# A change to a kernel

A Trainium2 kernel in raw Bass. Each change is traced through the code before it is run; then its result is given, and at the end why.

## The inputs

From the reference program:

~~~python
D_MODEL = 1024
BATCH = 1
SEQ = 256
DEPTH = 2
HEAD_DIM = 64
N_HEADS_A = D_MODEL // (2 * HEAD_DIM)
N_HEADS_B = D_MODEL // (2 * HEAD_DIM)
N_HEADS_C = D_MODEL // (2 * HEAD_DIM)
A_WIDTH = N_HEADS_A * HEAD_DIM
B_WIDTH = N_HEADS_B * HEAD_DIM
HYB_IN = 3 * A_WIDTH + 3 * B_WIDTH + N_HEADS_B
DIFF_QK = 2 * N_HEADS_C * HEAD_DIM
DIFF_V = N_HEADS_C * 2 * HEAD_DIM
D_FF = 2816
CONV_WIDTH = 3
ROPE_THETA = 10000.0
DILATED_PATTERNS = ((128, 1), (512, 4), (2048, 16))
BLOCK_Q = 128
NORM_EPS = 1e-6
SUBLN_EPS = 1e-5
N_EVEN = (DEPTH + 1) // 2
N_ODD = DEPTH // 2
CHUNK = 64
Q_BLOCK = 128
EPS = 1e-6
A_HEADS = 8
A_NOPE = 64
A_ROPE = 32
A_VDIM = 64
A_QLORA = 256
A_KVLORA = 128
B_HEADS = 4
B_DIM = 64
POOL_WINDOWS = (2, 4, 8, 16)
POOL_CH = 64
A_WIDTH_2 = A_HEADS * A_VDIM
B_WIDTH_2 = B_HEADS * B_DIM
C_WIDTH = len(POOL_WINDOWS) * POOL_CH
D_MIX = A_WIDTH_2 + B_WIDTH_2 + C_WIDTH
A_IN = A_QLORA + A_KVLORA + A_ROPE
B_IN = 3 * B_WIDTH_2
D_IN = A_IN + B_IN + C_WIDTH
def setup_inputs(seed=0):
    out = dict(first_inputs(seed))
    for name, value in second_inputs(seed + 1).items():
        if name != "x":
            out[name + "_2"] = value
    return out
def setup_inputs(seed=0):
    import zlib
    import numpy as np
    out = dict(_drawn_inputs(seed))
    spreads = {}
    factors = {'q_norm_g_2': 5.3,
     'kv_norm_g_2': 3.049,
     'final_g_2': 21.821,
     'pool_scale_2': 2.824,
     'b_group_2': 15.222}
    for name, (base, spread) in spreads.items():
        noise = np.random.default_rng([zlib.crc32(name.encode()), seed]).standard_normal(out[name].shape)
        drawn = base * np.exp(spread * noise) if base else spread * noise
        out[name] = __import__('jax').numpy.asarray(drawn.astype(out[name].dtype))
    for name, factor in factors.items():
        out[name] = (out[name] * factor).astype(out[name].dtype)
    return out
~~~

## The kernel

This version passes the check below. Parts that the changes do not touch are left out, as marked.

~~~python
import math
import numpy as np
import concourse.bass as bass
from concourse import mybir
from contextlib import ExitStack
F32 = mybir.dt.float32
F32R = mybir.dt.float32r
ALU = mybir.AluOpType
ACT = mybir.ActivationFunctionType
AX = mybir.AxisListType
P = 128
S = 256
NT = S // P
D = 1024
KT = D // P
# ... lines 16 to 21 left out
EG = NE // NG
# ... lines 23 to 35 left out
C_HYB = 1
C_HYB_OUT = C_HYB + 12
C_FFN = [C_HYB_OUT + 4, 0]
C_DIFF = C_FFN[0] + 3 * NFB
C_DIFF_OUT = C_DIFF + 12
# ... lines 41 to 47 left out
S_LAYER = [C_LAYER[0], C_LAYER[0] + C_MOE]
# ... lines 49 to 51 left out
CAP = 64
NPAIR = NE // 2
# ... lines 54 to 80 left out
    at, out = 0, {}
# ... lines 82 to 85 left out
SMALL, SMALL_N = _columns([
# ... lines 87 to 89 left out
CONST, CONST_N = _columns([
    ("ident", P), ("ones", P), ("minus_half", 16), ("upper", P), ("dilated", 384), ("causal", 384), ("chunked", 384),
    ("strict", 384), ("cos_q", NT * HD), ("sin_q", NT * HD), ("cos_k", NT * HD), ("sin_k", NT * HD),
    ("cos_m", NT * 32), ("sin_m", NT * 32), ("pool", 4 * 384), ("iota", 8), ("iota64", 8),
    ("inv_c", 4),
    ("before", P), ("slot", P), ("chunk_of", 24)])
MLA_BANKS = (2, 0)
# ... lines 97 to 107 stand in the diff
def build(nc, x, stream, router, small, const, fgain, out):
    es = ExitStack()
    with es:
        def sb(name, shape, dt=F32):
            return es.enter_context(nc.sbuf_tensor(name, shape, dt))
# ... lines 113 to 120 left out
        tok = sb("tok", [P, NT, D])
        xh_at = -(-nc.sbuf_base // 32) * 32
        xh = sb("x_high", [P, KT, S], F32R)
        xl = sb("x_low", [P, KT, S], F32R)
# ... lines 125 to 143 left out
        den = sb("den", [P, 16, NT])
        rden = sb("rden", [P, 16, NT])
# ... lines 146 to 169 left out
        gain_sub = sb("gain_sub", [P, 1])
        lamb = sb("lam", [P, 8])
# ... lines 172 to 209 left out
        router_wh, router_wl = (sb(f"router_{n}", [P, KT * (NG + NE)], F32R) for n in ("high", "low"))
# ... lines 211 to 213 left out
        B = [es.enter_context(nc.psum_tensor(f"bank{i}", [P, 512], F32)) for i in range(8)]
# ... lines 215 to 219 left out
        ssq_ready, rstd_ready, tok_ready = map(sem, ("ssq_ready", "rstd_ready", "tok_ready"))
        pool_step = sem("pool_step")
        t_done, t_high, t_low = map(sem, ("t_done", "t_high_ready", "t_low_ready"))
        h_ready, bank_done = sem("h_ready"), sem("bank_done")
        dve_step, act_step = sem("dve_step"), sem("act_step")
# ... lines 225 to 227 left out
        s_done, nm_ready, p_ready, p_tr, pT_ready, pv_done, o_done = map(sem, (
# ... lines 229 to 235 left out
        head_normed = sem("heads_normed")
# ... lines 237 to 258 left out
        def cs(name, a=0, b=None):
            lo, hi = CONST[name]
            return con[:, lo + a:hi if b is None else lo + b]
        def ps(name, a=0, b=None):
            lo, hi = SMALL[name]
            return sml[:, lo + a:hi if b is None else lo + b]
        ident = cs("ident")
        @block.sync
        def _(sync):
# ... lines 268 to 320 left out
            for l in range(LAYERS):
                last = S_LAYER[l] + C_MOE - 1
# ... lines 323 to 332 left out
        def _(pool):
            step = [0]
            def link(ins):
                step[0] += 1
                ins.then_inc(pool_step, 1)
                pool.wait_ge(pool_step, step[0])
# ... lines 339 to 352 left out
            for j in range(8):
                pool.wait_ge(hss_ready, j + 1)
                cols = slice(2 * j, 2 * j + 2)
                link(nc.gpsimd.tensor_scalar(msq[:, cols], hss[:, cols], 1.0 / P, SUB_EPS, ALU.mult, ALU.add))
                nc.gpsimd.tensor_tensor(hrs[:, cols], msq[:, cols], cs("minus_half", 0, 2), ALU.pow).then_inc(hrs_ready, 1)
                if j < 7:
                    pool.wait_ge(hrs_ready, j + 1)
                    o = tok[:, :, j * P:(j + 1) * P]
                    nc.gpsimd.tensor_tensor(o, o, hrs[:, cols].unsqueeze(2).broadcast_to([P, NT, P]), ALU.mult)\
                        .then_inc(head_normed, 1)
            rms(True)
            rms()
            for l in range(LAYERS):
# ... lines 366 to 371 left out
                link(nc.gpsimd.tensor_scalar(msq[:, 4:8], msq[:, 0:4], 1.0, EPS, ALU.mult, ALU.add))
# ... lines 373 to 375 left out
                with pool.If(pool.value_load(route_i[0:1, 0:1], min_val=0, max_val=1)):
                    for e in range(NE):
                        pool.wait_ge(over_turn[l], 3 + 12 * e if e else 1)
                        for j, c in enumerate((expert_up(l, e), expert_up(l, e) + 1, expert_down(l, e))):
# ... lines 380 to 382 left out
        def _(act):
            step = [0]
            norm = [0]
            def link(ins):
                step[0] += 1
                ins.then_inc(act_step, 1)
                act.wait_ge(act_step, step[0])
            def split(c, off=0):
# ... lines 391 to 396 left out
                for half in range(2):
                    cols = slice(half * n, half * n + n)
                    act.wait_ge(half_in[u][half], (off + c // RING) * 16 + 16)
                    nc.scalar.activation(wh[:, u, cols], raw[:, u, cols], ACT.Copy).then_inc(w_high, 1)
            def rms(additions, by_half=False):
                for i, (t, half) in enumerate(HALVES[by_half]):
                    if additions:
                        act.wait_ge(h_ready, 4 * (additions - 1) + i + 1)
                    elif half == 0:
                        act.wait_ge(x_in[t], 16)
# ... lines 407 to 417 stand in the diff
            def one(k):
                return cs("ones", 0, 1)
            def qkT_copy(n, dst, tile, rows=P):
                for t in range(NT):
                    act.wait_ge(qk_tr, 2 * n + t + 1)
                    nc.scalar.activation(dst[0:rows, tile:tile + 4, t * P:(t + 1) * P],
                                         B[6 + t][0:rows, :].rearrange("p (a s) -> p a s", a=4), ACT.Copy)\
                        .then_inc(qkT_ready, 1)
            def copy_v(c, banks, at, src=None):
                act.wait_ge(chunk_used, c + 1)
                for t in range(NT):
                    nc.scalar.activation(v[:, t, at:at + 512], B[banks + t][:, :], ACT.Copy).then_inc(v_ready, 1)
            def softmaxes(first, heads, between=None):
                for a in heads:
                    if a >= 2:
                        act.wait_ge(p_tr, first + a - 1)
                    for t, lo, hi in ((0, 0, 128), (1, 128, 384)):
                        act.wait_ge(nm_ready, 2 * (first + a) + t + 1)
                        ins = nc.scalar.activation(pr[:, a % 2, lo:hi], sm[:, a % 2, lo:hi], ACT.Exp,
                                                   bias=nmax[:, a, t:t + 1], scale=-1.0,
                                                   accum_out=den[:, a, t:t + 1])
                    ins.then_inc(p_ready, 1)
                    if between is not None:
                        between(a)
            def head_squares(a):
                if a % 2 and a >= 3:
                    j = (a - 3) // 2
                    act.wait_ge(o_done, 16 + 2 * j + 2)
                    for t in range(NT):
                        ins = nc.scalar.activation(gate[:, t, j % 2 * P:(j % 2 + 1) * P],
                                                   tok[:, t, j * P:(j + 1) * P], ACT.Square,
# ... lines 449 to 465 left out
            def glu(l):
                c0 = C_FFN[l]
                nc_b, nc_w = SMALL["conv_b"][0] + l * FT, SMALL["conv_w"][0] + l * 3 * FT
                def tile(f, fi, u, c, off, lookahead):
# ... lines 470 to 474 left out
                    nc.scalar.activation(conv[:, u, :], B[4 + u][:, 0:S], ACT.Identity, bias=bcol,
                                         scale=wcol).then_inc(conv_init, 1)
# ... lines 477 to 480 left out
                def high_part(fi, u, buf, free):
                    act.wait_ge(hid_ready, fi + 1)
                    if free is not None:
                        act.wait_ge(chunk_used, free)
                    nc.scalar.activation(gh[:, buf, u, :], hid[:, u, :], ACT.Copy).then_inc(g_high, 1)
# ... lines 486 to 503 left out
            def moe(l):
# ... lines 505 to 512 left out
                def spread_copy(q):
                    act.wait_ge(spread_done, q0 + q + 1)
                    turned = B[1 if q else 2][:, 0:NT * (P + 2 * NE)].rearrange("p (t n) -> p t n", t=NT)
                    nc.scalar.activation(spread[:, q % 3, :, :], turned[:, :, 0:P], ACT.Copy).then_inc(spread_ready, 1)
# ... lines 517 to 521 left out
                for p in range(NPAIR):
# ... lines 523 to 530 left out
                    nc.scalar.activation(hidT[:, :, :], B[0][:, 0:2 * P].rearrange("p (k s) -> p k s", k=2), ACT.Copy)\
# ... lines 532 to 534 left out
                    for half in range(2 * (p % 2)):
# ... lines 536 to 539 left out
                        nc.scalar.activation(ys_high[:, half * 512:(half + 1) * 512], B[2 + half][:, :], ACT.Copy)\
# ... lines 541 to 543 left out
                with act.If(overflow):
                    turn_is = over_turn[l]
                    act.wait_ge(turn_is, 2)
                    for k in range(KT):
                        ins = nc.scalar.activation(xg[0][:, k, :], B[k // 2][:, (k % 2) * S:(k % 2 + 1) * S], ACT.Copy,
                                                   scale=ps("norm2_g", l * KT + k, l * KT + k + 1))
                    ins.then_inc(turn_is, 1)
                    with act.Fori(0, NE) as e:
                        for t in range(NT):
# ... lines 553 to 555 left out
                            nc.scalar.activation(hidT[:, :, :], B[1][:, 0:2 * P].rearrange("p (k s) -> p k s", k=2), ACT.Copy)\
# ... lines 557 to 564 left out
            high(T_L0, xh, lambda k: ps("attn_g", k, k + 1), 0)
# ... lines 566 to 575 left out
            high(T_L0O, xh, one, C_HYB_OUT)
            plain(C_HYB_OUT, 3)
            rms(1, True)
            high(T_F0, xh, lambda k: ps("ffn_g", k, k + 1), C_FFN[0])
            split(C_FFN[0] - 1 + AHEAD)
            glu(0)
            rms(2)
            high(T_L1, xh, lambda k: ps("attn_g", KT + k, KT + k + 1), C_DIFF)
            act.wait_ge(lam_sum, 1)
# ... lines 585 to 592 stand in the diff
            split(C_FFN[1] - 1 + AHEAD)
            glu(1)
            rms(4)
            for l in range(LAYERS):
                c0 = S_LAYER[l]
                rms(5 + 2 * l)
                high(t_layer(l, 0), xh, lambda k: ps("norm1_g", l * KT + k, l * KT + k + 1), c0)
                plain(c0, 2)
                act.wait_ge(chunk_used, c0 + 2)
                for t in range(NT):
                    for j, (a, b) in enumerate(((0, 256), (256, 384))):
# ... lines 604 to 607 left out
                high(t_layer(l, 1), ch, lambda k: ps("c_g", l * 3 + k, l * 3 + k + 1), c0)
# ... lines 609 to 612 left out
                def stick(function, first, n, ready, done, x, **kw):
                    for i in range(first, first + n):
                        act.wait_ge(ready, 4 * l + i + 1)
                        nc.scalar.activation(x[:, i, :], x[:, i, :], function, **kw).then_inc(done, 1)
                def mla_plain(i, at, with_v):
# ... lines 618 to 620 left out
                    for t in range(NT):
                        src = B[first + t][:, 0:512 if with_v else 384].rearrange("p (a d) -> p a d", a=4)
                        if with_v:
                            nc.scalar.activation(v[:, t, 256 * (i % 2):256 * (i % 2) + 256].rearrange("p (a d) -> p a d", a=4),
                                                 src[:, :, HD:2 * HD], ACT.Copy).then_inc(v_ready, 1)
                        nc.scalar.activation(mla_tok[i % 2][:, t, :].rearrange("p (a d) -> p a d", a=4)[:, :, 0:HD],
                                             src[:, :, 0:HD], ACT.Copy).then_inc(mla_q_copied, 1)
# ... lines 628 to 640 left out
                def other_mixers(a):
                    if a == 2:
                        act.wait_ge(pool_d, l + 1)
                        for j in range(2):
                            ins = nc.scalar.activation(dT[:, 2 * j:2 * j + 2, :],
                                                       B[6 + j][0:HD, :].rearrange("p (g s) -> p g s", g=2), ACT.Copy)
# ... lines 647 to 650 left out
                high(t_layer(l, 2), xh, one, c0 + C_OUT2)
# ... lines 652 to 654 left out
                nc.scalar.activation(router_wh[:, :], router_raw, ACT.Copy).then_inc(router_high, 1)
                plain(c0 + C_OUT2, 2)
                rms(6 + 2 * l, True)
                high(t_layer(l, 3), xh, lambda k: ps("norm2_g", l * KT + k, l * KT + k + 1), c0 + C_MOE)
                for t in range(NT):
                    nc.scalar.activation(tok_high[:, t, :], tok[:, t, :], ACT.Copy).then_inc(tok_high_ready, 1)
# ... lines 661 to 665 left out
        def _(dve):
            step = [0]
            tt, ts, stt = nc.vector.tensor_tensor, nc.vector.tensor_scalar, nc.vector.scalar_tensor_tensor
            def link(ins):
                step[0] += 1
                ins.then_inc(dve_step, 1)
                dve.wait_ge(dve_step, step[0])
# ... lines 673 to 683 left out
                    split(c + AHEAD)
            def normed(n):
                dve.wait_ge(rstd_ready, 2 * n + 1)
                ts(tok[:, 0, :], h[:, 0, :], rstd[:, 0:1], None, ALU.mult).then_inc(tok_ready, 1)
                dve.wait_ge(rstd_ready, 2 * n + 2)
# ... lines 689 to 696 stand in the diff
                        ALU.mult, ALU.subtract).then_inc(t_low, 1)
            def one(k):
                return cs("ones", 0, 1)
            def rope(n, c, banks, cos, sin):
                dve.wait_ge(chunk_used, c + 1)
                for t in range(NT):
                    src = B[banks + t][:, :].rearrange("p (a d) -> p a d", a=8)
                    co = cs(cos, t * HD, (t + 1) * HD).unsqueeze(1).broadcast_to([P, 8, HD])
# ... lines 705 to 712 left out
                    tt(qk_tok[:, t, :], rope_a[:, t, :], rope_b[:, t, :], ALU.add).then_inc(qk_tok_ready, 1)
            def scaled(n, c, banks, parts):
                dve.wait_ge(chunk_used, c + 1)
                for t in range(NT):
                    dve.wait_ge(qk_tr, 2 * (n - 1) + t + 1)
                    for a, b, f in parts:
                        ins = ts(qk_tok[:, t, a:b], B[banks + t][:, a:b], f, None, ALU.mult)
                    ins.then_inc(qk_tok_ready, 1)
            def attention(first, n, masks, scale, dv, diff, between=None, score_bank=0, turned_bank=6, score_banks=2):
                def scores(a):
                    dve.wait_ge(s_done, first + a + 1)
                    if a >= 2:
                        dve.wait_ge(p_ready, first + a - 1)
                    for t, lo, hi in ((0, 0, 128), (1, 128, 384)):
                        nc.vector.tensor_tensor_reduce(
                            sm[:, a % 2, lo:hi], B[score_bank + a % score_banks][:, lo:hi], masks(a)[:, lo:hi], -scale, 3e38,
# ... lines 729 to 744 stand in the diff
                    dve.wait_ge(dve_step, scale_step[a])
                    dve.wait_ge(pv_done, first + a + 1)
                    z = B[4 + a // 2 % 2][:, 0:4 * dv]
                    if not diff:
                        r = rden[:, a - 1:a + 1, :].rearrange("p j t -> p t j").unsqueeze(3).broadcast_to([P, NT, 2, dv])
                        o = tok[:, :, (a - 1) * dv:(a + 1) * dv].rearrange("p t (j d) -> p t j d", j=2)
                        tt(o, z.rearrange("p (t j d) -> p t j d", t=NT, j=2), r, ALU.mult).then_inc(o_done, 2)
                        return
                    r = rden[:, a - 1:a + 1, :].unsqueeze(3).broadcast_to([P, 2, NT, dv])
                    both = conv.rearrange("p j (t d) -> p j t d", t=NT)
# ... lines 755 to 761 stand in the diff
                    scores(1)
                def rest():
                    probs(0)
# ... lines 765 to 773 stand in the diff
                return start, rest
            def last_head_norm():
                dve.wait_ge(hrs_ready, 8)
                for t in range(NT):
                    o = tok[:, t, 7 * P:8 * P]
                    ins = ts(o, o, hrs[:, 14 + t:15 + t], None, ALU.mult)
                dve.wait_ge(head_normed, 7)
                ins.then_inc(tok_ready, 2)
            banks_read = [0]
            def add_bank(t, half, c):
                if c is None:
                    banks_read[0] += 1
                    dve.wait_ge(bank_done, banks_read[0])
# ... lines 787 to 789 left out
                tt(h[:, t, cols], h[:, t, cols], B[2 * half + t][:, :], ALU.add).then_inc(h_ready, 1)
            def out_projection(c0, more=True):
                split(c0 + AHEAD)
                split(c0 + 1 + AHEAD)
                for half in range(2):
                    add_bank(0, half, None)
                    add_bank(1, half, c0 + 2 * half + 1)
                    if half == 0 and more:
                        split(c0 + 2 + AHEAD)
            def glu(l):
                c0 = C_FFN[l]
                cw = SMALL["conv_w"][0] + l * 3 * FT
                def tile(f, fi, u, buf):
# ... lines 803 to 805 left out
                    stt(conv[:, u, 1:S], B[4 + u][:, 0:S - 1], w1, conv[:, u, 1:S], ALU.mult, ALU.add)\
                        .then_inc(conv_ready, 1)
                    dve.wait_ge(conv_ready, fi * 2 + 1)
                    stt(conv[:, u, 2:S], B[4 + u][:, 0:S - 2], w0, conv[:, u, 2:S], ALU.mult, ALU.add)\
# ... lines 810 to 831 left out
            def route(l):
# ... lines 833 to 845 left out
                def token_low(t):
                    dve.wait_ge(tok_high_ready, NT * l + t + 1)
                    tt(tok_low[:, t, :], tok[:, t, :], tok_high[:, t, :].bitcast(F32), ALU.subtract).then_inc(tok_low_ready, 1)
# ... lines 849 to 852 left out
                ts(rT, B[0][0:n, 0:S], bias, None, ALU.add).then_inc(r_biased, 1)
# ... lines 854 to 869 left out
                both = rw[:, 10:18:7, 0:NT * EG].rearrange("p j (t e x) -> p t e j x", t=NT, x=2)
# ... lines 871 to 902 left out
            def moe(l):
                p0, q0 = l * NPAIR, l * NQUAD
                def slots_odd(g, j, bank):
                    dve.wait_ge(gx_done, 4 * (l * NG + g) + j + 1)
                    gain = ps("norm2_g", l * KT + 2 * j, l * KT + 2 * j + 2).unsqueeze(2).broadcast_to([P, 2, 4 * CAP])
# ... lines 908 to 917 left out
                def add():
# ... lines 919 to 935 left out
                for p in range(NPAIR):
# ... lines 937 to 939 left out
                    stt(m_hidden[:, :], m_gate[:, :], comb[:, p:p + 1], B[0][:, DE:2 * DE], ALU.mult, ALU.mult).then_inc(m_hid, 1)
# ... lines 941 to 969 left out
            def gained(n, ready):
                dve.wait_ge(fg_in, 16 * ready)
                for t in range(NT):
                    dve.wait_ge(rstd_ready, 2 * n + t + 1)
                    stt(h[:, t, :], h[:, t, :], rstd[:, t:t + 1], fg[:, :], ALU.mult, ALU.mult).then_inc(h_ready, 2)
# ... lines 975 to 988 left out
            ts(gain_sub[:, :], ps("subln"), 1.0 - LAM_INIT, None, ALU.mult).then_inc(lam_sum, 1)
            dve.wait_ge(const_in, 16)
            dve.wait_ge(f_z, 1)
            stt(f_w[1], f_w[0], -1.0, f_w[0], ALU.mult, ALU.min).then_inc(f_neg, 1)
            link(ts(f_w[4], f_w[0], -1.0, 0.0, ALU.mult, ALU.max))
            dve.wait_ge(f_ln, 1)
            dve.wait_ge(f_neg, 1)
            link(tt(f_w[5], f_w[4], f_w[3], ALU.add))
            link(nc.vector.memset(f_w[2], 1.0))
            nc.vector.tensor_tensor_scan(f_w[4], f_w[2], f_w[5], 0.0, ALU.mult, ALU.add)\
                .then_inc(negc_ready, 1)
            def forget_masks(first):
                for i in range(first, first + 4):
# ... lines 1002 to 1004 left out
                    tt(forget_mask[i][:, 0:P], rows[:, 0:P], cs("causal", 0, P), ALU.add)
                    tt(forget_mask[i][:, P:384], rows, cs("causal", P, 384), ALU.add).then_inc(fmask_ready, 1)
            def projections(c0, qk_first, kinds, start, between=None):
                for g in range(6):
# ... lines 1009 to 1013 left out
                    if between is not None and g in (2, 3):
# ... lines 1015 to 1029 left out
            nc.vector.engine_nop().then_inc(tok_ready, 2)
            low(T_L0O, xl, xh, one)
            out_projection(C_HYB_OUT)
            normed(1)
            low(T_F0, xl, xh, lambda k: ps("ffn_g", k, k + 1))
            split(C_FFN[0] - 1 + AHEAD)
            glu(0)
            normed(2)
            low(T_L1, xl, xh, lambda k: ps("attn_g", KT + k, KT + k + 1))
            dve.wait_ge(lam_exp, 1)
            link(tt(lamb[:, 5:6], lamb[:, 3:4], lamb[:, 2:3], ALU.subtract))
            link(ts(lamb[:, 6:7], lamb[:, 5:6], -LAM_INIT, None, ALU.add))
# ... lines 1042 to 1049 stand in the diff
            split(C_FFN[1] - 1 + AHEAD)
            glu(1)
            gained(4, 1)
            for l in range(LAYERS):
                c0 = S_LAYER[l]
# ... lines 1055 to 1060 left out
                low(t_layer(l, 0), xl, xh, lambda k: ps("norm1_g", l * KT + k, l * KT + k + 1))
                plain(c0, 4)
                dve.wait_ge(c_rstd_ready, l + 1)
                for t in range(NT):
                    ts(c_tok[:, t, 0:256], B[t][:, 0:256], crs[:, 2 * t:2 * t + 1], None, ALU.mult)
                    ts(c_tok[:, t, 256:384], B[t][:, 256:384], crs[:, 2 * t + 1:2 * t + 2], None, ALU.mult)
# ... lines 1067 to 1070 left out
                    tt(kr_tok[:, t, :], rope_a[:, t, 0:32], rope_b[:, t, 0:32], ALU.add).then_inc(c_tok_ready, 1)
                scaled(n, c0 + 3, 2, [(0, 256, HD ** -0.5), (256, 512, 1.0)])
                low(t_layer(l, 1), cl, ch, lambda k: ps("c_g", l * 3 + k, l * 3 + k + 1))
                def stick_masked(first):
                    for i in range(first, first + 2):
                        dve.wait_ge(z_done, 4 * l + i + 1)
                        link(tt(zm[:, i, :], B[4 + i % 2][:, 0:384], cs("strict"), ALU.add))
                        stt(sw[:, i, :], zm[:, i, :], -1.0, zm[:, i, :], ALU.mult, ALU.min).then_inc(na_ready, 1)
                def mla_rotated(i):
                    first = MLA_BANKS[i]
                    for t in range(NT):
# ... lines 1082 to 1090 left out
                        tt(mla_tok[i][:, t, :].rearrange("p (a d) -> p a d", a=4)[:, :, 64:96], a, b, ALU.add)\
# ... lines 1092 to 1108 left out
                for i in range(4):
                    dve.wait_ge(ln_ready, 4 * l + i + 1)
                    stt(sw[:, i, :], zm[:, i, :], 0.0, sw[:, i, :], ALU.max, ALU.add).then_inc(sp_ready, 1)
# ... lines 1112 to 1115 left out
                def other_outputs(a):
                    if a == 6:
                        dve.wait_ge(pool_y, l + 1)
                        scale = ps("pool_scale", l * 256, l * 256 + 256).unsqueeze(1).broadcast_to([P, NT, 256])
# ... lines 1120 to 1125 left out
                nc.vector.engine_nop().then_inc(tok_ready, 2)
# ... lines 1127 to 1137 left out
        def _(pe):
# ... lines 1139 to 1145 left out
            def group(c0, n, banks, width, q=None, done=None):
                kt = KT // n
                for j in range(n):
                    u = (c0 + j) % RING
                    for t in range(NT):
                        for kk in range(kt):
                            k = j * kt + kk
                            if t == 0 and kk % (kt // 2) == 0:
                                low_half(c0 + j, kk // (kt // 2))
                            if q is not None and t == 0:
                                pe.wait_ge(t_low, T_BASE[q] + k + 1)
                            ins = product(banks[t], xh[:, k, t * P:(t + 1) * P], xl[:, k, t * P:(t + 1) * P],
                                          wh[:, u, kk * width:(kk + 1) * width], wl[:, u, kk * width:(kk + 1) * width],
                                          k == 0, k == KT - 1)
                        if done is not None and j == n - 1 and t < NT - 1:
                            ins.then_inc(done, 1)
                    ins.then_inc(chunk_used, 1)
                    yield j
            def narrow(high, low, width, o, q):
                for k in range(KT):
                    lo = k * width
                    pe.wait_ge(t_low, T_BASE[q] + k + 1)
                    ins = product(o[0:width, 0:S], high[:, lo:lo + width], low[:, lo:lo + width], xh[:, k, :], xl[:, k, :],
                                  k == 0, k == KT - 1)
                return ins
            def run(steps):
                for _ in steps:
                    pass
            def normed_transposes(q):
                n = toks[0]
                toks[0] += 3
                pe.wait_ge(tok_ready, n + 1)
                for t in range(NT):
                    for b in range(4):
                        if t and b % 2 == 0:
                            pe.wait_ge(tok_ready, n + 2 + b // 2)
                        first = 4 * (b // 2) + b % 2
                        for k in (first, first + 2):
                            at = t_place(k)[1] * S + t * P
                            ins = nc.tensor.transpose(B[4 + b][:, at:at + P], tok[:, t, k * P:(k + 1) * P], ident)
                        if t:
                            ins.then_inc(t_done, 1)
            def transposes(q, src, need, nk=KT, sem=None):
                pe.wait_ge(tok_ready if sem is None else sem, need)
                for b in range(T_BANKS[q]):
                    for k in (k for k in range(nk) if t_place(k)[0] == b):
                        for t in range(NT):
# ... lines 1193 to 1198 stand in the diff
                for t in range(NT):
                    pe.wait_ge(qk_tok_ready, 2 * n + t + 1)
                    if n:
                        pe.wait_ge(qkT_ready, 2 * (n - 1) + t + 1)
                    for j in range(4):
                        ins = nc.tensor.transpose(B[6 + t][0:width, j * P:(j + 1) * P],
                                                  src[:, t, j * width:(j + 1) * width], ident)
                    ins.then_inc(qk_tr, 1)
            def forget_rows(first):
# ... lines 1208 to 1211 left out
                for i in range(first, first + 4):
                    row = ident[0:8, i:i + 1].broadcast_to([8, P])
# ... lines 1214 to 1216 left out
            def projections(c0, n0, q, start, between=None):
                for g in range(6):
# ... lines 1219 to 1225 left out
                    for j in group(c0 + 2 * g, 2, [B[b][:, :], B[b + 1][:, :]], 512, q if g == 0 else None):
                        if j == 0 and 1 <= g <= 4:
                            qk_transposes(n0 + g - 1)
                        if j == 0 and g in (2, 3) and between is not None:
# ... lines 1230 to 1234 left out
            def attention(first, n, operands, v_of, dv, diff=False, between=None, score_bank=0, turned_bank=6, by_pair=False):
                def pair_scores(a):
                    if a >= 4:
                        pe.wait_ge(nm_ready, 2 * (first + a - 2))
                    for lo, hi, t in ((0, 128, 0), (128, 384, 1)):
                        for h in (a, a + 1):
                            q, k = operands(h)
                            ins = mm(B[h % 4][:, lo:hi], q[:, t * P:(t + 1) * P], k[:, 0:hi - lo], start=True, stop=True)
                            if t:
                                ins.then_inc(s_done, 1)
                def scores(a):
# ... lines 1246 to 1249 left out
                    for lo, hi, t in ((0, 128, 0), (128, 384, 1)):
                        ins = mm(o[:, lo:hi], q[:, t * P:(t + 1) * P], k[:, 0:hi - lo], start=True, stop=True)
                    ins.then_inc(s_done, 1)
                def turn(a):
# ... lines 1254 to 1256 left out
                    for j in range(3):
                        ins = nc.tensor.transpose(B[turned_bank + a % 2][:, j * P:(j + 1) * P], pr[:, a % 2, j * P:(j + 1) * P], ident)
                    ins.then_inc(p_tr, 1)
                def values(a):
                    pe.wait_ge(pT_ready, first + a + 1)
                    if a >= 4 and a % 2 == 0:
                        pe.wait_ge(o_done, first + a - 2)
                    j = a % 2
                    z0, z1 = (B[4 + a // 2 % 2][:, i * dv:(i + 1) * dv] for i in ((2 * j, 2 * j + 1) if diff else (j, 2 + j)))
# ... lines 1266 to 1275 left out
                def rest():
# ... lines 1277 to 1279 left out
                    for a in range(n):
# ... lines 1281 to 1283 left out
                        elif a + 2 < n:
                            scores(a + 2)
                        if between is not None:
                            between(a)
                        if a + 1 < n:
# ... lines 1289 to 1298 stand in the diff
                    for half in range(2):
                        for k in range(2):
                            if t == 0 and half == 0:
                                low_half(c, k, off)
                            lo = k * D + half * 512
                            ins = product(B[2 * half + t][:, :], gh[:, buf, k, t * P:(t + 1) * P],
                                          gl[:, buf, k, t * P:(t + 1) * P], wh[:, u, lo:lo + 512], wl[:, u, lo:lo + 512],
                                          first and k == 0, last and k == 1, skip_group_check=True)
                        if last and not (t and half):
                            ins.then_inc(bank_done, 1)
                ins.then_inc(chunk_used, 1)
            def glu(l):
                c0 = C_FFN[l]
                f0 = l * FT
                def up(fi, u, c, off, q=None):
                    if u is not None and (not isinstance(off, int) or c >= c0 + 2):
                        pe.wait_ge(hid_ready, fi - 1)
                    s = c % RING
                    for g in range(2):
                        for k in range(KT):
# ... lines 1319 to 1321 left out
                            if q is not None and g == 0:
                                pe.wait_ge(t_low, T_BASE[q] + max(k, 2) + 1)
                            ins = product(B[4 + u][:, g * S:(g + 1) * S], wh[:, s, lo:lo + P], wl[:, s, lo:lo + P],
                                          xh[:, k, :], xl[:, k, :], k == 0, k == KT - 1)
# ... lines 1326 to 1341 left out
            def moe(l):
# ... lines 1343 to 1397 left out
                def down(p):
# ... lines 1399 to 1405 left out
                    last = p == NPAIR - 1
# ... lines 1407 to 1464 left out
                with pe.If(overflow):
# ... lines 1466 to 1477 left out
                    with pe.Fori(0, NE) as e:
                        pe.wait_ge(over_in[l], e * 48 + 48)
                        for t in range(NT):
# ... lines 1481 to 1487 left out
                            for k in range(2):
                                ins = nc.tensor.transpose(B[1][:, k * P:(k + 1) * P], m_hidden[:, k * P:(k + 1) * P], ident)
# ... lines 1490 to 1499 left out
            toks = [0]
            def tokens_ready():
                toks[0] += 2
                return toks[0]
# ... lines 1504 to 1507 left out
                r = (a % 2) * HD
                return qT[r:r + HD, a // 2, :], kT[r:r + HD, a // 2, :]
            start, rest = attention(0, 16, head_rows, lambda a, t: v[:, t, a * HD:(a + 1) * HD], HD, by_pair=True)
            projections(C_HYB, 0, None, start, forget_rows)
# ... lines 1512 to 1519 stand in the diff
            start, rest = attention(16, 16, head_rows, lambda a, t: v[:, t, (a // 2) * P:(a // 2 + 1) * P], P, True, by_pair=True)
# ... lines 1521 to 1528 stand in the diff
                c0 = S_LAYER[l]
                n = 8 + 5 * l
                vr = 8 + 6 * l
                normed_transposes(t_layer(l, 0))
                run(group(c0, 2, [B[0][:, 0:G0W], B[1][:, 0:G0W]], G0W, t_layer(l, 0)))
                run(group(c0 + 2, 2, [B[2][:, :], B[3][:, :]], G1W))
                pe.wait_ge(c_tok_ready, 2 * l + 2)
                for j in group(c0 + 4, 2, [B[0][:, :], B[1][:, :]], G2W):
# ... lines 1537 to 1650 left out
def _constants():
    f = np.float32
    con = np.zeros((P, CONST_N), f)
    def put(name, a):
        lo, hi = CONST[name]
# ... lines 1656 to 1664 left out
    count = sum(((lag >= 0) & (lag % d == 0) & (lag <= w)).astype(np.int64) for w, d in ((128, 1), (512, 4), (2048, 16)))
# ... lines 1666 to 1700 left out
def _stream(a):
    out = np.zeros((NCHUNK, P, CH), np.float32)
    def tiles(w):
# ... lines 1704 to 1708 left out
        for lo, hi in groups:
# ... lines 1710 to 1724 left out
    for l in range(LAYERS):
# ... lines 1726 to 1731 left out
        c0 = C_LAYER[l]
# ... lines 1733 to 1736 left out
        for e in range(NE):
            gate, up, down = (a[k][l, e // EG, e % EG] for k in ("w_gate_2", "w_up_2", "w_down_2"))
            both = np.concatenate([tiles(gate), tiles(up)], axis=2)
# ... lines 1740 to 1747 left out
def _small(a):
    small = np.zeros((P, SMALL_N), np.float32)
    def put(name, part):
        lo, hi = SMALL[name]
# ... lines 1752 to 1785 left out
~~~

## The check

Each version is built for the chip and then run in the instruction-level simulator with its race detector on. The run must end, and the outputs must be finite and agree with the reference within bounds. A version can fail by a data race, a semaphore race, a deadlock, NaN or inf, wrong values, a read of memory that it has not written, or a refusal by the build. The simulator fills memory that was never written with NaN and refuses most reads of bytes that still belong to an earlier tile. The race detector takes semaphore waits and drains, with what follows from them, as order. Queue order serves between TensorE's matmuls and transposes, except in the row-tile case below; on another engine it does not order a compute instruction's write after an earlier compute instruction's read, whatever the distance. It also counts as data races, when nothing orders them, two engines on one PSUM bank and 32-partition quadrant, reads included; two matmuls from different row tiles of one tiling mode into one bank and quadrant; and two Pool instructions in which different Q7 cores both read or both write the same 16 partitions, the cores being counted from each operand's start partition. A wait on an engine's compute instruction covers its earlier compute instructions. Most reads of SBUF or PSUM bytes last written under another tensor's name are refused, padding included.

## Change 1, to the kernel above

~~~diff
--- before.py
+++ after.py
@@ -97,11 +97,14 @@
 CONST_HEAD = CONST["minus_half"][1]
 T_TILES = [8, 8, 8, 8, 8, 8] + [8, 3, 8, 8] * LAYERS
 T_BASE = [sum(T_TILES[:q]) for q in range(len(T_TILES) + 1)]
-T_BANKS = [2 * (n // 3) for n in T_TILES]
+T_BY_TILE = (1, 4)
+T_BANKS = [5 if q in T_BY_TILE else 2 * (n // 3) for q, n in enumerate(T_TILES)]
 T_BANK_BASE = [sum(T_BANKS[:q]) for q in range(len(T_BANKS) + 1)]
 HALVES = {False: [(0, 0), (0, 1), (1, 0), (1, 1)], True: [(0, 0), (1, 0), (0, 1), (1, 1)]}
 def t_place(k):
     return 2 * (k // 4) + k % 2, k % 4 // 2
+def t_event(q, k):
+    return T_BANK_BASE[q] + (5 if q in T_BY_TILE and k == 7 else t_place(k)[0] + 1)
 T_L0, T_L0O, T_F0, T_L1, T_L1O, T_F1 = range(6)
 def t_layer(l, j):
     return 6 + 4 * l + j
@@ -407,11 +410,11 @@
                     cols = slice(half * 512, half * 512 + 512)
                     nc.scalar.activation(tok[:, t, cols], h[:, t, cols], ACT.Square, scale=float(D) ** -0.5,
                                          accum_out=ssq[:, t, half:half + 1]).then_inc(ssq_ready, 1)
-            def high(q, dst, gain, free):
+            def high(q, dst, gain, free, tiles=None):
                 act.wait_ge(chunk_used, free) if free else None
-                for k in range(T_TILES[q]):
+                for k in range(T_TILES[q]) if tiles is None else tiles:
                     b, at = t_place(k)
-                    act.wait_ge(t_done, T_BANK_BASE[q] + b + 1)
+                    act.wait_ge(t_done, t_event(q, k))
                     if at:
                         act.wait_ge(t_low, T_BASE[q] + k - 1)
                     nc.scalar.activation(dst[:, k, :], B[4 + b][:, at * S:at * S + S], ACT.Copy, scale=gain(k)).then_inc(t_high, 1)
@@ -585,8 +588,9 @@
             nc.scalar.activation(lamb[:, 2:4], lamb[:, 0:2], ACT.Exp).then_inc(lam_exp, 1)
             projections(C_DIFF, 4, 16)
             softmaxes(16, range(2, 16), head_squares)
+            high(T_L1O, xh, lambda k: gain_sub[:, 0:1], C_DIFF_OUT, range(2))
             head_squares(17)
-            high(T_L1O, xh, lambda k: gain_sub[:, 0:1], C_DIFF_OUT)
+            high(T_L1O, xh, lambda k: gain_sub[:, 0:1], 0, range(2, 8))
             plain(C_DIFF_OUT, 3)
             rms(3, True)
             high(T_F1, xh, lambda k: ps("ffn_g", KT + k, KT + k + 1), C_FFN[1])
@@ -689,8 +693,8 @@
                 for half in range(2):
                     cols = slice(half * 512, half * 512 + 512)
                     ts(tok[:, 1, cols], h[:, 1, cols], rstd[:, 1:2], None, ALU.mult).then_inc(tok_ready, 1)
-            def low(q, dst, hi, gain):
-                for k in range(T_TILES[q]):
+            def low(q, dst, hi, gain, tiles=None):
+                for k in range(T_TILES[q]) if tiles is None else tiles:
                     b, at = t_place(k)
                     dve.wait_ge(t_high, T_BASE[q] + k + 1)
                     stt(dst[:, k, :], B[4 + b][:, at * S:at * S + S], gain(k), hi[:, k, :].bitcast(F32),
@@ -729,16 +733,13 @@
                             ALU.add, ALU.min, nmax[:, a, t:t + 1]).then_inc(nm_ready, 1)
                 def probs(a):
                     dve.wait_ge(p_tr, first + a + 1)
-                    step[0] += 1
-                    nc.vector.reciprocal(rden[:, a, :], den[:, a, :]).then_inc(dve_step, 1)
+                    if a % 2:
+                        step[0] += 1
+                        nc.vector.reciprocal(rden[:, a - 1:a + 1, :], den[:, a - 1:a + 1, :]).then_inc(dve_step, 1)
+                        scale_step[a] = step[0]
                     if a >= 2:
                         dve.wait_ge(pv_done, first + a - 1)
                     nc.vector.tensor_copy(prT[:, a % 2, :], B[turned_bank + a % 2][:, 0:384]).then_inc(pT_ready, 1)
-                    if diff and a % 2:
-                        dve.wait_ge(dve_step, step[0])
-                        step[0] += 1
-                        ts(rden[:, a, :], rden[:, a, :], lamb[:, 6:7], None, ALU.mult).then_inc(dve_step, 1)
-                    scale_step[a] = step[0]
                 def outputs(a):
                     if a % 2 == 0:
                         return
@@ -755,7 +756,8 @@
                     step[0] += 1
                     tt(both, z.rearrange("p (j t d) -> p j t d", j=2, t=NT), r, ALU.mult).then_inc(dve_step, 1)
                     dve.wait_ge(dve_step, step[0])
-                    tt(tok[:, :, a // 2 * dv:(a // 2 + 1) * dv], both[:, 0], both[:, 1], ALU.add).then_inc(o_done, 2)
+                    stt(tok[:, :, a // 2 * dv:(a // 2 + 1) * dv], both[:, 1], lamb[:, 6:7], both[:, 0], ALU.mult, ALU.add)\
+                        .then_inc(o_done, 2)
                 scale_step = {}
                 def start():
                     scores(0)
@@ -765,9 +767,9 @@
                     for a in range(n):
                         if a + 2 < n:
                             scores(a + 2)
+                        outputs(a)
                         if a + 1 < n:
                             probs(a + 1)
-                        outputs(a)
                         if between is not None:
                             between(a)
                     dve.wait_ge(o_done, first + n)
@@ -1042,8 +1044,9 @@
             start, rest = attention(16, 16, lambda a: cs("causal"), 1.0, P, True, None, 0, 6, 4)
             projections(C_DIFF, 4, kinds1, start)
             rest()
+            low(T_L1O, xl, xh, lambda k: gain_sub[:, 0:1], range(5))
             last_head_norm()
-            low(T_L1O, xl, xh, lambda k: gain_sub[:, 0:1])
+            low(T_L1O, xl, xh, lambda k: gain_sub[:, 0:1], range(5, 8))
             out_projection(C_DIFF_OUT)
             normed(3)
             low(T_F1, xl, xh, lambda k: ps("ffn_g", KT + k, KT + k + 1))
@@ -1193,6 +1196,21 @@
                             at = t_place(k)[1] * S + t * P
                             ins = nc.tensor.transpose(B[4 + b][:, at:at + P], src[:, t, k * P:(k + 1) * P], ident)
                     ins.then_inc(t_done, 1)
+            def tile_transposes(q, done, counts):
+                for b in range(4):
+                    if b % 2 == 0:
+                        pe.wait_ge(done, counts[b // 2])
+                    for k in (k for k in range(7) if t_place(k)[0] == b):
+                        for t in range(NT):
+                            at = t_place(k)[1] * S + t * P
+                            ins = nc.tensor.transpose(B[4 + b][:, at:at + P], tok[:, t, k * P:(k + 1) * P], ident)
+                    ins.then_inc(t_done, 1)
+            def last_tile(q, done, count):
+                pe.wait_ge(done, count)
+                pe.wait_ge(t_low, T_BASE[q] + 6)
+                for t in range(NT):
+                    ins = nc.tensor.transpose(B[7][:, S + t * P:S + (t + 1) * P], tok[:, t, 7 * P:8 * P], ident)
+                ins.then_inc(t_done, 1)
             def ready(q):
                 pe.wait_ge(t_low, T_BASE[q + 1])
             def qk_transposes(n, width=P, src=qk_tok):
@@ -1289,10 +1307,12 @@
                             turn(a + 1)
                         values(a)
                 return start, rest
-            def out_projection(c0, q):
+            def out_projection(c0, q, last=None, count=None):
                 for half in range(2):
-                    run(group(c0 + 2 * half, 2, [B[2 * half][:, :], B[2 * half + 1][:, :]], 512, None if half else q,
-                              bank_done))
+                    for j in group(c0 + 2 * half, 2, [B[2 * half][:, :], B[2 * half + 1][:, :]], 512, None if half else q,
+                                   bank_done):
+                        if last is not None and half == 0 and j == 0:
+                            last_tile(q, last, count)
             def down(c, off, buf, last, first=False):
                 u = c % RING
                 for t in range(NT):
@@ -1512,8 +1532,9 @@
             pe.wait_ge(v_ready, 4)
             rest()
             pe.wait_ge(const_in, 16)
-            transposes(T_L0O, tok, tokens_ready())
-            out_projection(C_HYB_OUT, T_L0O)
+            tokens_ready()
+            tile_transposes(T_L0O, o_done, (8, 14))
+            out_projection(C_HYB_OUT, T_L0O, o_done, 16)
             normed_transposes(T_F0)
             glu(0)
             normed_transposes(T_L1)
@@ -1521,8 +1542,9 @@
             projections(C_DIFF, 4, T_L1, start)
             pe.wait_ge(v_ready, 8)
             rest()
-            transposes(T_L1O, tok, tokens_ready())
-            out_projection(C_DIFF_OUT, T_L1O)
+            tokens_ready()
+            tile_transposes(T_L1O, head_normed, (4, 7))
+            out_projection(C_DIFF_OUT, T_L1O, tok_ready, toks[0])
             normed_transposes(T_F1)
             glu(1)
             for l in range(LAYERS):
~~~

### Trace

1. Diff hunks in order.
- Constants: `T_BY_TILE = (1, 4)`; `T_BANKS` becomes 5 for T_L0O and T_L1O; `t_event` gives the `t_done` offset.
- ACT `high`: optional `tiles`, waits `t_event(q, k)`.
- ACT main: `high(T_L1O, ..., range(2))` before `head_squares(17)`, the rest after it.
- DVE `low`: optional `tiles`.
- DVE `probs`: one reciprocal per pair of heads on `rden`; the `lamb` scaling leaves.
- DVE `outputs`: final add becomes `stt` with scalar `lamb[:, 6:7]`.
- DVE `rest`: `outputs(a)` moves ahead of `probs(a + 1)`.
- DVE main: `low(T_L1O, ..., range(5))` before `last_head_norm()`, tiles 5 to 7 after it.
- PE: `tile_transposes` and `last_tile` on banks B[4] to B[7]; `out_projection` calls `last_tile` after the first group step.
- PE main: both output projections use `o_done` (8, 14), 16 or `head_normed` (4, 7) with `tok_ready`.

2. Event counts. `t_place(k)` gives banks 0,1,0,1,2,3,2,3 for k = 0..7, with the second half for k = 2,3,6,7. `tile_transposes` makes one `t_done` increment for each b in 0..3 (k = 0,2; 1,3; 4,6; 5), and `last_tile` makes the fifth. `t_event` gives 5 for k = 7 and bank + 1 otherwise, so T_BANKS = 5 agrees with five increments. For the q outside the tuple, k = 7 gives `t_place(7)[0] + 1` = 4 as before. `T_BANK_BASE` sums the new list, so later bases shift by the right amount.

3. Token data for T_L0O. `outputs(a)` for odd a writes `tok[:, :, (a - 1) * dv:(a + 1) * dv]` with dv = 64, which is exactly tile a // 2, and adds 2 to `o_done`. Count 8 covers tiles 0..3, count 14 covers tiles 0..6, count 16 covers tile 7. As far as the SBUF operand goes, the waits match.

4. `rden` pairs. At a = 1 `probs(1)` waits `p_tr` 2 and takes the reciprocal of `den[:, 0:2, :]`; PE turned head 1 after ACT's `p_ready` for it, and ACT's earlier head 0 precedes that. `scale_step[1]` is recorded, and `outputs(1)` waits `dve_step` at that count before reading. At a = 15 the same holds for `den[:, 14:16, :]`. Only odd keys are read, since even a returns first. The increments on `dve_step` stay counted by `step[0]`.

5. The `stt`: both[:,1] * lam + both[:,0]. Before, head a's rden carried the factor `lamb[:, 6:7]`, and a is the odd head, index 1 of the pair. The algebra is the same. `lamb[:, 6:7]` is made under a `link` before this attention starts. `both` is awaited through `dve_step`. The operands are SBUF fp32.

6. DVE order. New trip a: `scores(a + 2)`, `outputs(a)`, `probs(a + 1)`. `outputs(1)` needs `pv_done` 2. PE trip a = 1 issues `turn(2)` and then `values(1)`, and `values(1)` needs `pT_ready` 2, given by `probs(1)` in trip 0. `turn(2)` needs the softmax of head 2, whose scores DVE has already handled. `values(4)` wants `o_done` 2, given by outputs(1). No cycle appears in the printed lines.

7. PSUM banks under the early transposes. Attention puts its products into `B[4 + a // 2 % 2]`. Pair 6 (a = 12, 13) uses B[4], and pair 7 (a = 14, 15) uses 4 + 7 % 2, that is B[5]. The readers are `outputs(13)` and `outputs(15)`. `tile_transposes` writes B[4] at b = 0 and B[5] at b = 1, both under the single wait `pe.wait_ge(done, counts[b // 2])` with counts[0] = 8.

8. Is B[4] free at b = 0? PE's `values(15)` waits `pT_ready` 16, which comes from `probs(15)` in DVE trip a = 14. `outputs(13)` ran in trip 13, before it on the same engine, and a wait on a compute instruction covers the engine's earlier compute instructions. The read of pair 6 is thus covered, by the reordering of step 6. B[6] was read last by `probs(14)` and B[7] by `probs(15)`, so `pT_ready` 16 covers both banks.

9. Is B[5] free at b = 1? `outputs(15)` waits `pv_done` 16, set by `values(15)`, then reads `z = B[5][:, 0:256]`. It increments `o_done` from 14 to 16. PE after `values(15)` meets: end of `rest`, `pe.wait_ge(const_in, 16)`, and `o_done >= 8`, already true because `values(14)` waited for 12. It issues k = 0 and 2 into B[4], then k = 1: t = 0 writes `B[5][:, 0:128]`, t = 1 writes `B[5][:, 128:256]`, then k = 3 writes columns 256..511. Nothing waits for `o_done` 16 here; the first such wait is in `last_tile`, after the first group step. The `o_done` 14 wait sits at b = 2, after B[5] is already written, and would not cover outputs(15) anyway.

10. Could another wait imply that read is over? `pT_ready` 16 is before `outputs(15)` in DVE order (trip 14 against trip 15). `tokens_ready()` now only advances a Python counter; the wait on `tok_ready` that came after DVE's `dve.wait_ge(o_done, first + n)` left with the old `transposes` call. `const_in` is a load semaphore. The printed tail of PE `rest` ends at `values(a)`. Lines 1266 to 1275 sit before or within `values`' issue and `start`; a wait there for `outputs(15)` could not be met before `values(15)` raises `pv_done`, and the printed code after that has none. So the TensorE write of B[5] and the VectorE read of z are unordered, on the same bytes of the same bank and on all quadrants. The Trainium skill's PSUM page makes two engines on one bank and quadrant a collision even at disjoint columns; here the bytes overlap too.

11. The second layer repeats it. `tile_transposes(T_L1O, head_normed, (4, 7))`: `head_normed` 4 says Pool scaled tiles 0..3, which needs `o_done` for pairs 0..3 only. With diff, z of pair 7 fills B[5][:, 0:512], read by `outputs(31 - 16)`. b = 1 again writes B[5] with nothing that follows from that read.

12. Remaining places, for deadlock. T_L1O: ACT high tiles 0,1 need `t_done` events 1 and 2, which need `head_normed` 4. DVE low 0..4 needs ACT's high 2..4, issued after `head_squares(17)`, which needs `o_done` 32, done before DVE leaves `rest`. `high` k = 2 wants `t_low` base + 1, given by low(0). Tile 4 needs `head_normed` 7, which needs `hrs_ready` 7 and earlier squares. DVE then reaches `last_head_norm`, whose `hrs_ready` 8 comes from the squares of pair 7. PE's first group step wants `t_low` up to base + 4; `last_tile` wants base + 6, which low(5) gives, and `tok_ready`, given by `last_head_norm`. `last_tile` writes B[7]'s second half after low(5) has read the first half, so the bank is free. This chain ends.

13. Weighing. Counts, tiles, reciprocals and semaphore chains hold up. The first fault met is in T_L0O: transposes of tiles 1 and 3 into B[5] are ordered only after `o_done` 8, while `outputs(15)` still has to read pair 7's values from B[5]. It exists on every schedule as a missing order. Wrong values could follow, but the race detector should report first. The forecast is a data race on PSUM.

Verdict before the run: it fails with a data race (chance of passing: 4 in 100).

### Result

The version failed with a data race.

~~~text
PsumBankConflict: PSUM bank conflict (core 0): DVE READ(bank5) and the earlier PE WRITE(bank5) both use PSUM bank 5, partitions 0-31, and nothing orders them: the earlier instruction is PE instruction #504 and engine DVE is only synchronized with PE instructions through #496.
Prior Instruction I-6215 :  PE Matmult out=[dt.float32@bank5_set+384:[[512, 128], [1, 128]]] in=[dt.float32@const_sb_set:[[4412, 128], [1, 128]], dt.float32@tok_set+1408:[[2048, 128], [1, 128]]] start_tensor_calc=True stop_tensor_calc=True is_transpose=True tile_size=(128, 128) tile_position=(0, 0)  update:S[t_done]++1
Current Instruction I-3661 : DVE TensorTensor out=[dt.float32@tok_set+896:[[2048, 128], [1024, 2], [1, 128]]] in=[dt.float32@bank5_set:[[512, 128], [1, 256]], dt.float32@rden_set+28:[[32, 128], [1, 2], [2, 2], [0, 64]]] op=AluOpType.mult  update:S[o_done]+=2
~~~

## Trying a fix

Step 9 found it. PE #504 writes `bank5` columns 384 to 511 from tok+1408: k = 3, t = 1. The DVE read, rden+28 into tok+896, is `outputs(15)`. Waiting for `o_done` 16 at b = 1, and 32 in step 11's repeat, supplies the missing order.

~~~diff
--- before.py
+++ after.py
@@ -1197,8 +1197,10 @@
                             ins = nc.tensor.transpose(B[4 + b][:, at:at + P], src[:, t, k * P:(k + 1) * P], ident)
                     ins.then_inc(t_done, 1)
-            def tile_transposes(q, done, counts):
+            def tile_transposes(q, done, counts, free):
                 for b in range(4):
                     if b % 2 == 0:
                         pe.wait_ge(done, counts[b // 2])
+                    if b == 1:
+                        pe.wait_ge(o_done, free)
                     for k in (k for k in range(7) if t_place(k)[0] == b):
                         for t in range(NT):
@@ -1534,5 +1536,5 @@
             pe.wait_ge(const_in, 16)
             tokens_ready()
-            tile_transposes(T_L0O, o_done, (8, 14))
+            tile_transposes(T_L0O, o_done, (8, 14), 16)
             out_projection(C_HYB_OUT, T_L0O, o_done, 16)
             normed_transposes(T_F0)
@@ -1544,5 +1546,5 @@
             rest()
             tokens_ready()
-            tile_transposes(T_L1O, head_normed, (4, 7))
+            tile_transposes(T_L1O, head_normed, (4, 7), 32)
             out_projection(C_DIFF_OUT, T_L1O, tok_ready, toks[0])
             normed_transposes(T_F1)
~~~

The read of `z` comes before the `o_done` increment that reaches 16 or 32, so the waits order both layers' writes of B[5]. `outputs(15)` needs only `pv_done` from `values(15)`, already issued, so no cycle forms. B[4] stays early, and `last_tile` keeps its place. The remaining risk is a second fault in the reordered second layer, or a left-out user of the event counts; on the printed lines neither shows. Chance of passing: 79 in 100.

The patched version passed the check.

The run confirms that the build, both layers' order and the outputs pass in the simulator; the patched version was not run on a chip. The patch cures the fault. It gives up an overlap: in T_L0O the transposes into B[6] and B[7] now also follow `o_done` 16, though their count asks for 14. The forecast's "needs only `pv_done`" is false: `outputs(15)` also waits for `dve_step`. The second layer's wait was not tested alone.

## Why change 1 failed

A count that says the source tiles are written does not say that the destination bank is free. The PSUM page of the Trainium skill makes a TensorE write beside a VectorE read of one bank and quadrant a collision, so on a chip the run can end with an error and wrong data when the two overlap in time. If the transposes of tile 1 come first, they also overwrite columns 0 to 255, which `outputs(15)` still has to read. Before the change, `transposes` waited for `tok_ready`, raised after `dve.wait_ge(o_done, first + n)`.

The trace in hindsight. The forecast before the first run was right. Steps 7 to 10 decided it. Two clauses are false. Step 8 credits the reordering of step 6 for covering pair 6's read of bank 4. In the old order too `outputs(13)` ran in trip 13, before `probs(15)` in trip 14, so `pT_ready` 16 covered it either way. The conclusion of step 8 stands. Step 13 says that the transposes into B[5] are ordered only after `o_done` 8. By steps 8 and 9 they also follow `values(14)`'s wait for 12 and, through `pT_ready` 16, `outputs(13)`; only `outputs(15)` is left open.

Step 10 touched left-out lines 1266 to 1275, but argued from `pv_done` rather than guessing; the message bears it out. Step 4 took PE's wait before `turn` from lines not printed.

Step 11's second place was never reported by a run, since the first layer failed first; the patched version guards it with `o_done` 32. The passing run shows no deadlock of the kind considered in steps 6 and 12.

To carry over. When transposes are moved earlier onto counts that say their source tiles are written, check separately that every other engine's last access to each destination PSUM bank is ordered before the transposes that write it. Here the formula `4 + a // 2 % 2` names the last pair of heads to use each of B[4] and B[5].
